# A change to a kernel

A Trainium2 kernel in Tile. Each change is traced through the code before it is run; then its result is given, and at the end why.

## The inputs

From the reference program:

~~~python
D_MODEL = 1024
BATCH = 1
SEQ = 512
DEPTH = 1
N_HEADS = 4
HEAD_DIM = D_MODEL // 8
MIX_W = N_HEADS * HEAD_DIM
N_BRANCH = 3
CHUNK = 64
GLA_RANK = 16
GLA_TAU = 16
CONV_K = 4
D_FF = 4 * D_MODEL
EPS = 1e-6
kernel_name = 'hybrid_mlstm_gla_gdn_block'
_first_inputs = setup_inputs
_narrow_inputs = setup_inputs
~~~

The reference program's inputs, by name, type and shape:

~~~text
x: float32 [1, 512, 1024]
w_in: float32 [1, 1024, 9248]
b_if: float32 [1, 8]
w_gla_lr: float32 [1, 16, 512]
b_gla: float32 [1, 512]
conv_gdn: float32 [1, 4, 1536]
a_log: float32 [1, 4]
dt_bias: float32 [1, 4]
g_norm_mix: float32 [1, 1024]
g_norm_mlp: float32 [1, 1024]
g_head_mlstm: float32 [1, 512]
g_head_gla: float32 [1, 512]
g_head_gdn: float32 [1, 512]
w_up: float32 [1, 3, 512, 1024]
w_out: float32 [1, 1024, 1024]
w_mlp_in: float32 [1, 1024, 4096]
w_mlp_out: float32 [1, 4096, 1024]
g_final: float32 [1024]
~~~

## The kernel

This version passes the check below. Parts that the changes do not touch are left out, as marked.

~~~python
from contextlib import ExitStack
import concourse.bass as bass
import concourse.tile as tile
from concourse import mybir
from concourse._compat import with_exitstack
F32 = mybir.dt.float32
F32R = mybir.dt.float32r
I32 = mybir.dt.int32
U8 = mybir.dt.uint8
AF = mybir.ActivationFunctionType
ALU = mybir.AluOpType
P = 128
D = 1024
S = 512
H = 4
NC = 4
MW = 512
DFF = 4096
EPS = 1e-6
NEG = -1.0e30
NSLOT = 47
SLOTN = 516
NTMP = 5
C_ID, C_M0, C_M1, C_SGN, C_LV, C_N = 0, 128, 256, 384, 385, 545
P_GMIX, P_GMLP, P_GM, P_GL, P_GD, P_BGLA, P_CONV, P_BIAS, P_ALOG, P_N = 0, 8, 16, 20, 24, 28, 32, 80, 81, 82
T_DK, T_DV, T_DQ, T_MQ, T_MK, T_LQ, T_LK, T_GATE = 0, 2, 4, 6, 8, 10, 12, 14
G_DZ, G_MV, G_MO, G_LV, G_LR = 0, 1, 2, 3, 4
class Stream:
    def __init__(self):
        self.t = 0.0
        self.done = {}
        self.sides = []
    def cost(self, us):
        self.t += us
    def mark(self, key, lat=2.0):
        self.done[key] = self.t + lat
    def add(self, gen):
        self.sides.append([gen, 0.0, None])
    def poll(self):
        again = True
        while again:
            again = False
            for sd in list(self.sides):
                gen, ready, need = sd
                if need is not None:
                    if not all(k in self.done for k in need):
                        continue
                    ready = sd[1] = max(ready, max(self.done[k] for k in need))
                    sd[2] = None
                if ready > self.t:
                    continue
                try:
                    y = next(gen)
                except StopIteration:
                    self.sides.remove(sd)
                    continue
                if isinstance(y, tuple):
                    sd[2] = y
                else:
                    sd[1] = self.t + y
                again = True
                break
    def drain(self, key):
        while key not in self.done:
            self.t += 0.5
            self.poll()
            assert self.sides or key in self.done, key
        self.t = max(self.t, self.done[key])
@with_exitstack
def hybrid_block(ctx, tc, x, w_cm, w_tm, w_sc, w_up, w_out, w_mi, w_mo, w_lr, prm, cst, g_fin, out, dbg=None):
    nc = tc.nc
    cp = ctx.enter_context(tc.tile_pool(name="cp", bufs=1))
    wp = ctx.enter_context(tc.tile_pool(name="wp", bufs=3))
    sp = ctx.enter_context(tc.tile_pool(name="sp", bufs=NSLOT))
    ep = ctx.enter_context(tc.tile_pool(name="ep", bufs=1))
    tp = ctx.enter_context(tc.tile_pool(name="tp", bufs=2))
    gp = ctx.enter_context(tc.tile_pool(name="gp", bufs=4, space=bass.MemoryType.PSUM))
    mp = ctx.enter_context(tc.tile_pool(name="mp", bufs=4, space=bass.MemoryType.PSUM))
    st = Stream()
    ctx.enter_context(tc.manual_schedule(engines={mybir.EngineType.PE}))
    def slot(name, dt=F32, n=S):
        return sp.tile([P, SLOTN], dt, name=name, tag="s")[:, :n]
    def tmp(name, dt=F32):
        return ep.tile([P, S], dt, name=name, tag="e", bufs=NTMP)
    def gps(name):
        return gp.tile([P, 512], F32, name=name, tag="g")
    def mps(name):
        return mp.tile([P, 512], F32, name=name, tag="m")
    def small(name, n, dt=F32, bufs=4):
        return tp.tile([P, n], dt, name=name, tag=f"t{n}", bufs=bufs)
    def h4(t):
        return t.rearrange("p (a b) -> p a b", a=4)
    def bc(col, n=P):
        return col.unsqueeze(2).broadcast_to([col.shape[0], col.shape[1], n])
    def blk(i, w=P):
        return slice(i * w, (i + 1) * w)
    def mm(o, a, b, start=True, stop=True):
        nc.tensor.matmul(o, a, b, start=start, stop=stop)
        st.cost(max(0.056, o.shape[-1] / 600.0))
    def tr(o, a, idn=None):
        nc.tensor.transpose(o, a, ident if idn is None else idn)
        st.cost(max(0.056, o.shape[-1] / 1200.0))
    def mm3(ps, ah, al, bh, bl, first, last):
        nc.tensor.matmul(ps, al, bh, start=first, stop=False)
        nc.tensor.matmul(ps, ah, bl, start=False, stop=False)
        nc.tensor.matmul(ps, ah, bh, start=False, stop=last)
        st.cost(3 * max(0.109, ps.shape[-1] / 2360.0))
    def rsqrt(o, v, n):
        i = small("rs_i", n, I32)
        t = small("rs_t", n)
        y = i.bitcast(F32)
        nc.vector.tensor_single_scalar(i, v.bitcast(I32), 1, op=ALU.logical_shift_right)
        nc.vector.tensor_scalar(i, i, -1.0, float(0x5F3759DF), op0=ALU.mult, op1=ALU.add)
        for k in range(3):
            nc.vector.tensor_mul(t, y, y)
            nc.vector.scalar_tensor_tensor(t, t, -0.5, v, op0=ALU.mult, op1=ALU.mult)
            nc.vector.scalar_tensor_tensor(o if k == 2 else y, t, 1.5, y, op0=ALU.add, op1=ALU.mult)
    cs = cp.tile([P, C_N], F32, name="cs")
    pr = cp.tile([P, P_N], F32, name="pr")
    nc.scalar.dma_start(cs[:, :C_LV], cst[:, :C_LV])
    nc.scalar.dma_start(pr, prm)
    ident = cs[:, C_ID:C_ID + P]
    ones = cp.tile([P, 1], F32, name="ones")
    nc.gpsimd.memset(ones, 1.0)
    xh = cp.tile([P, 8, S], F32R, name="uh", tag="uh")
    xl = cp.tile([P, 8, S], F32R, name="ul", tag="ul")
    def norm_tile(src, r, gcol, dh, dl, t, nm):
        for hf in range(2):
            un = tmp(f"{nm}n{t}{hf}")
            if hf == 0:
                nc.scalar.mul(un, src[hf], r)
            else:
                nc.vector.tensor_scalar_mul(un, src[hf], r)
            ps = mps(f"{nm}p{t}{hf}")
            for j in range(4):
                tr(ps[:, blk(j)], un[:, blk(j)])
            for j in range(4):
                k = hf * 4 + j
                g = pr[:, gcol + k:gcol + k + 1]
                nc.scalar.mul(dh[:, k, blk(t)], ps[:, blk(j)], g)
                nc.vector.scalar_tensor_tensor(dl[:, k, blk(t)], ps[:, blk(j)], g, dh[:, k, blk(t)].bitcast(F32),
                                               op0=ALU.mult, op1=ALU.subtract)
    def row_rstd(halves, nm):
        ss = small(nm + "ss", 2)
        for hf in range(2):
            sq = tmp(nm + "sq")
            nc.scalar.activation(sq, halves[hf], AF.Square, accum_out=ss[:, hf:hf + 1])
        v = small(nm + "v", 1)
        nc.vector.tensor_add(v, ss[:, 0:1], ss[:, 1:2])
        nc.vector.tensor_scalar(v, v, 1.0 / D, EPS, op0=ALU.mult, op1=ALU.add)
        r = small(nm + "r", 1)
        rsqrt(r, v, 1)
        return r
    rsc = tp.tile([P, 8, 32], F32, name="rsc", bufs=1)
    for t in range(4):
        xs = [slot(f"x{t}{hf}") for hf in range(2)]
        for hf in range(2):
            nc.sync.dma_start(xs[hf], x[blk(t), hf * 512:(hf + 1) * 512])
        if t == 0:
            nc.sync.dma_start(rsc, w_sc)
        r = row_rstd(xs, f"x{t}")
        norm_tile(xs, r, P_GMIX, xh, xl, t, "u")
    def load_w(src, name):
        a, b = src.shape[1], src.shape[2]
        r = wp.tile([P, a, b], F32, name=name + "r", tag="raw")
        nc.sync.dma_start(r, src)
        h_ = wp.tile([P, a, b], F32R, name=name + "h", tag="wh")
        l_ = wp.tile([P, a, b], F32R, name=name + "l", tag="wl")
        nc.scalar.copy(h_, r)
        nc.vector.tensor_sub(l_, r, h_.bitcast(F32))
        return h_, l_
    def load_w1(src, name):
        r = wp.tile([P, 512], F32, name=name + "r", tag="raw")
        nc.sync.dma_start(r, src)
        h_, l_ = slot(name + "h", F32R), slot(name + "l", F32R)
        nc.scalar.copy(h_, r)
        nc.vector.tensor_sub(l_, r, h_.bitcast(F32))
        return h_, l_
    def proj_cm(idx, name, evac):
        for j in range(2):
            wh, wl = load_w(w_cm[2 * idx + j], f"{name}{j}")
            ps = gps(f"{name}p{j}")
            for k in range(8):
                mm3(ps, wh[:, k], wl[:, k], xh[:, k], xl[:, k], k == 0, k == 7)
                st.poll()
            evac(j, ps)
        st.mark(name)
    def proj_tm(g, name, evac):
        pss = [gps(f"{name}p{t}") for t in range(4)]
        for half in range(2):
            for q in range(2):
                wh, wl = load_w(w_tm[g, 2 * half + q], f"{name}{half}{q}")
                for t in range(4):
                    for kk in range(2):
                        k = half * 4 + q * 2 + kk
                        mm3(pss[t], xh[:, k, blk(t)], xl[:, k, blk(t)], wh[:, kk], wl[:, kk], k == 0, k == 7)
                    if half and q:
                        evac(t, pss[t])
                    st.poll()
        st.mark(name)
    def silu_to(dst, ps, name):
        sg = tmp(name)
        nc.scalar.activation(sg, ps, AF.Sigmoid)
        nc.vector.tensor_mul(dst, sg, ps)
    def softplus_(yt, nm):
        e = tmp(nm + "e")
        nc.scalar.activation(e, yt, AF.Abs)
        nc.scalar.activation(e, e, AF.Exp, scale=-1.0)
        ln = tmp(nm + "ln")
        nc.scalar.activation(ln, e, AF.Ln, bias=1.0)
        w = tmp(nm + "w")
        nc.vector.tensor_scalar(w, e, 1.0, -1.0, op0=ALU.add, op1=ALU.add)
        nc.gpsimd.tensor_sub(e, e, w)
        nc.gpsimd.tensor_add(ln, ln, e)
        nc.vector.scalar_tensor_tensor(yt, yt, 0.0, ln, op0=ALU.max, op1=ALU.add)
    def branch_out(tok, gcol, nm, res):
        for h in range(4):
            ps = mps(f"{nm}o{h}")
            for c in range(4):
                tr(ps[:, blk(c)], tok[c][:, blk(h)])
            g = pr[:, gcol + h:gcol + h + 1]
            hh = slot(f"{nm}hh{h}", F32R)
            hl = slot(f"{nm}hl{h}", F32R)
            nc.scalar.mul(hh, ps, g)
            nc.vector.scalar_tensor_tensor(hl, ps, g, hh.bitcast(F32), op0=ALU.mult, op1=ALU.subtract)
            res.append((hh, hl))
            yield 0.5
        st.mark(nm, 1.5)
    wsh = wp.tile([P, 8, P], F32R, name="wsh", tag="wh")
    wsl = wp.tile([P, 8, P], F32R, name="wsl", tag="wl")
    nc.gpsimd.memset(wsh.bitcast(F32), 0.0)
    nc.gpsimd.memset(wsl.bitcast(F32), 0.0)
    for d0, s0, n in ((0, 0, 20), (32, 20, 4), (64, 24, 4), (96, 28, 4)):
        nc.scalar.copy(wsh[:, :, d0:d0 + n], rsc[:, :, s0:s0 + n])
        nc.vector.tensor_sub(wsl[:, :, d0:d0 + n], rsc[:, :, s0:s0 + n], wsh[:, :, d0:d0 + n].bitcast(F32))
    psc = gps("psc")
    for t in range(4):
        for k in range(8):
            mm3(psc[:, blk(t)], wsh[:, k], wsl[:, k], xh[:, k, blk(t)], xl[:, k, blk(t)], k == 0, k == 7)
    nc.scalar.dma_start(cs[:, C_LV:], cst[:, C_LV:])
    st.mark("sc")
    rows = slot("rows")
    col = cp.tile([P, 4, 4, 4], F32, name="col")
    b_c, B_c, a_c, lb_c = (col[:, :, g].rearrange("p c h -> p h c") for g in range(4))
    cw = cp.tile([P, 7, 16], F32, name="cw")
    def hc(i):
        return cw[:, i].rearrange("p (h c) -> p h c", h=4)
    NB, BETA, NBE, ENM, EKT, RK, RQ = range(7)
    bl = cp.tile([P, 16], F32, name="bl")
    ebl = cp.tile([P, 16], F32, name="ebl")
    eb = cp.tile([P, 16], F32, name="eb")
    scr = nc.dram_tensor("scr_rows", (12, S), F32, kind="Internal").ap()
    em = [[None, None] for _ in range(4)]
    def gen_scalars():
        yield ("sc",)
        nc.scalar.copy(rows, psc)
        y = tmp("scy")
        nc.vector.tensor_scalar(y, rows, pr[:, P_BIAS:P_BIAS + 1], cs[:, C_SGN:C_SGN + 1], op0=ALU.add, op1=ALU.mult)
        li = tmp("li")
        nc.vector.tensor_copy(li[64:68], y[64:68])
        softplus_(y, "sc")
        scl = small("scl", 1)
        nc.scalar.activation(scl, pr[:, P_ALOG:P_ALOG + 1], AF.Exp)
        nc.vector.tensor_scalar(y, y, scl, -1.0, op0=ALU.mult, op1=ALU.mult)
        csum = tmp("csum")
        nc.gpsimd.memset(csum, 0.0)
# ... lines 267 to 318 left out
        def f(j, ps):
            h = h0 + j
            w = lambda i: pr[:, P_CONV + (which * 4 + h) * 4 + i:P_CONV + (which * 4 + h) * 4 + i + 1]
            a = slot(f"cv{which}{h}")
            nc.scalar.mul(a, ps, w(3))
            for d in (1, 2, 3):
                nc.vector.scalar_tensor_tensor(a[:, d:], ps[:, :S - d], w(3 - d), a[:, d:], op0=ALU.mult, op1=ALU.add)
            sg = tmp("cvs")
            nc.scalar.activation(sg, a, AF.Sigmoid)
            nc.gpsimd.tensor_mul(a, a, sg)
            dst[h] = a
            st.mark(f"cv{which}{h}", 6.0)
# ... lines 331 to 341 left out
        v4 = small("v4", 4)
# ... lines 343 to 356 left out
    def gen_v(h):
        yield (f"cv2{h}", "cols")
        pv = mps(f"pv{h}")
        for c in range(4):
            tr(pv[:, blk(c)], vc[h][:, blk(c)])
        t = slot(f"bv{h}")
        nc.vector.tensor_mul(h4(t), h4(pv), bc(cw[:, BETA, blk(h, 4)]))
        bvh[h] = t
    ub = slot("ub")
    ub4 = ub.rearrange("p (c h t) -> p c h t", c=4, h=4)
    def gen_q(h):
        yield (f"cv0{h}", f"kn{h}")
        sq = tmp("sqq")
# ... lines 370 to 373 left out
        for u in range(2):
# ... lines 375 to 382 left out
            for i in range(4):
                sl = blk(i, 32)
                (nc.vector if u else nc.gpsimd).tensor_scalar_mul(ub4[sl, 2 * u:2 * u + 2, h, :], em[h][u][sl, :, 1, sl], -1.0)
        psq = mps(f"psq{h}")
        for c in range(4):
            mm(psq[:, c:c + 1], sq[:, blk(c)], ones)
        v4 = small("v4", 4)
        nc.vector.tensor_scalar_add(v4, psq[:, :4], EPS)
        rsqrt(cw[:, RQ, blk(h, 4)], v4, 4)
        nc.vector.tensor_scalar_mul(cw[:, RQ, blk(h, 4)], cw[:, RQ, blk(h, 4)], float(P) ** -0.5)
        st.mark(f"pg{h}", 2.0)
    dz = [None] * 4
    hdT = []
    def gen_gdn():
        yield tuple(f"pg{h}" for h in range(4))
        scu = nc.dram_tensor("scr_u", (4, 32, 16, 32), F32, kind="Internal").ap()
        scx = nc.dram_tensor("scr_x", (4, 16, 32, 32), F32, kind="Internal").ap()
        Z = tp.tile([64, 32, 32], F32, name="Z", bufs=1)
        nc.sync.dma_start(scu.rearrange("i s c t -> (i s) (c t)"), ub)
        for i in range(4):
            nc.sync.dma_start(Z[blk(i, 16)], scu[i].rearrange("s c t -> c s t"))
        Zf = Z.rearrange("p a b -> p (a b)")
        tm = tp.tile([64, 256], F32, name="tmU", bufs=1)
        for s in range(30, 0, -1):
            n = 31 - s
            t_ = tm[:, :s * n].rearrange("p (a b) -> p a b", a=s)
            nc.vector.tensor_mul(t_, Z[:, 0:s, s:s + 1].broadcast_to([64, s, n]), Z[:, s:s + 1, s + 1:].broadcast_to([64, s, n]))
            nc.vector.tensor_add(Z[:, 0:s, s + 1:], Z[:, 0:s, s + 1:], t_)
        nc.vector.memset(Zf[:, ::33], 1.0)
        nc.sync.dma_start(scx.rearrange("i c s t -> (i c) (s t)"), Zf)
        xb = slot("xb")
        for i in range(4):
            nc.sync.dma_start(xb[blk(i, 32)].rearrange("p (c t) -> p c t", c=16), scx[i].rearrange("c s t -> s c t"))
        xb4 = xb.rearrange("p (c h t) -> p c h t", c=4, h=4)
        xn = slot("xn")
        nc.vector.transpose(xn, xb)
        xn4 = xn.rearrange("p (c h t) -> p c h t", c=4, h=4)
        for h in range(4):
            for i in range(4):
                for u in range(2):
                    (nc.vector if u else nc.gpsimd).tensor_copy(em[h][u][blk(i, 32), :, 1, blk(i, 32)], xb4[blk(i, 32), 2 * u:2 * u + 2, h, :])
        yield 42.0
        pY = mps("pY")
        for c in range(4):
            for h in range(4):
                o = blk(c * 4 + h, 32)
                for i in (0, 2):
                    mm(pY[blk(i + 1, 32), o], em[h][c // 2][blk(i, 32), c % 2, 1, blk(i + 1, 32)], xn4[blk(i, 32), c, h, :])
        Yt = slot("Yt")
        for i in (1, 3):
            nc.vector.tensor_scalar_mul(Yt[blk(i, 32)], pY[blk(i, 32)], -1.0)
        yield 2.5
        pZ = mps("pZ")
        pT = mps("pT")
        for c in range(4):
            for h in range(4):
# ... lines 439 to 456 left out
        for half in range(2):
# ... lines 458 to 463 left out
        for half in range(2):
# ... lines 465 to 475 left out
        for c in range(4):
# ... lines 477 to 526 left out
            for h in range(4):
                nc.vector.scalar_tensor_tensor(dz[c][:, blk(h)], o_[:, blk(h)], f4[:, h:h + 1], dz[c][:, blk(h)], op0=ALU.mult, op1=ALU.mult)
            hd.append(dz[c])
            if dbg is not None:
                nc.sync.dma_start(dbg["hd"][blk(c)], hd[c])
            yield 0.6
        yield 6.0
        yield from branch_out(hd, P_GD, "hd", hdT)
    for h in range(4):
        st.add(gen_k(h))
        st.add(gen_v(h))
        st.add(gen_q(h))
    st.add(gen_gdn())
    for i in range(2):
        proj_cm(T_DK + i, f"dk{i}", conv_evac(1, kc, 2 * i))
        proj_cm(T_DQ + i, f"dq{i}", conv_evac(0, qc, 2 * i))
        proj_cm(T_DV + i, f"dv{i}", conv_evac(2, vc, 2 * i))
    mq, mk = [None] * 4, [None] * 4
    def keep(dst, h0, nm, scale=None):
        def f(j, ps):
            t = slot(f"{nm}{h0 + j}")
            if scale is None:
                nc.scalar.copy(t, ps)
            else:
                nc.scalar.mul(t, ps, scale)
            dst[h0 + j] = t
        return f
    mv, smo = [None] * 4, [None] * 4
    def mv_evac(t, ps):
        v = slot(f"mv{t}", n=516).rearrange("p (h d) -> p h d", h=4)
        nc.vector.memset(v[:, :, P:P + 1], 1.0)
        nc.scalar.copy(v[:, :, :P], h4(ps))
        mv[t] = v
    hmT = []
    def gen_mlstm(h):
        yield ("mv", "mo", f"mk{h // 2}", "cols") + ((f"mqk{h - 1}",) if h else ())
        nm = ep.tile([P, S], F32, name=f"nm{h}", tag="nm", bufs=3)
        nc.gpsimd.dma_start(nm, scr[8 + h].partition_broadcast(P))
        md = ep.tile([P, S], F32, name=f"md{h}", tag="nm", bufs=3)
        nc.gpsimd.tensor_add(h4(md), h4(nm), cs[:, C_M0:C_M0 + P].rearrange("p (o b) -> p o b", o=1).broadcast_to([P, 4, P]))
        yield 4.0
        pt = []
        for j in range(4):
            e = ep.tile([P, S], F32, name=f"me{h}{j}", tag="me", bufs=5)
            bias = a_c[:, h, j:j + 1]
            nc.scalar.activation(e[:, blk(j)], md[:, blk(j)], AF.Exp, bias=bias)
            if j < 3:
                nc.scalar.activation(e[:, (j + 1) * P:], nm[:, (j + 1) * P:], AF.Exp, bias=bias)
            pq = mps(f"mqk{h}{j}")
            mm(pq[:, j * P:], mk[h][:, blk(j)], mq[h][:, j * P:])
            nc.vector.tensor_mul(e[:, j * P:], e[:, j * P:], pq[:, j * P:])
            pt.append(e)
            yield 1.0
        st.mark(f"mqk{h}", 0.0)
        yield 1.0
        for t2 in range(2):
            pn = mps(f"mn{h}{t2}")
            n2 = pn[:, :2 * (P + 1)].rearrange("p (t d) -> p t d", t=2)
            for tt in range(2):
                t = 2 * t2 + tt
                for j in range(t + 1):
                    mm(n2[:, tt], pt[j][:, blk(t)], mv[j][:, h, :], start=(j == 0), stop=(j == t))
            den = n2[:, :, P]
            d2 = small("d2", 2)
            nc.vector.tensor_scalar_mul(d2, den, -1.0)
            nc.vector.tensor_max(d2, d2, den)
            nc.vector.tensor_max(d2, d2, cw[:, ENM, h * 4 + 2 * t2:h * 4 + 2 * t2 + 2])
            r2 = small("r2", 2)
            nc.vector.reciprocal(r2, d2)
            for tt in range(2):
                t = 2 * t2 + tt
                nc.vector.scalar_tensor_tensor(smo[t][:, blk(h)], n2[:, tt, :P], r2[:, tt:tt + 1], smo[t][:, blk(h)], op0=ALU.mult, op1=ALU.mult)
            yield 0.5
        st.mark(f"mn{h}", 1.0)
    def gen_mfin():
        yield tuple(f"mn{h}" for h in range(4))
        hm = smo
        for t in range(4):
            ss = small("sso", 4)
            for h in range(4):
                sq = small("sqk", P)
                nc.scalar.activation(sq, hm[t][:, blk(h)], AF.Square, accum_out=ss[:, h:h + 1])
            v4 = small("v4", 4)
            nc.vector.tensor_scalar(v4, ss, 1.0 / P, EPS, op0=ALU.mult, op1=ALU.add)
            f4 = small("f4", 4)
            rsqrt(f4, v4, 4)
            nc.gpsimd.tensor_mul(h4(hm[t]), h4(hm[t]), bc(f4))
            if dbg is not None:
                nc.sync.dma_start(dbg["hm"][blk(t)], hm[t])
        yield 10.0
        yield from branch_out(hm, P_GM, "hm", hmT)
    for h in range(4):
        st.add(gen_mlstm(h))
    st.add(gen_mfin())
    def smo_evac(t, ps):
        smo[t] = slot(f"smo{t}")
        nc.scalar.activation(smo[t], ps, AF.Sigmoid)
    def dz_evac(t, ps):
        dz[t] = slot(f"dz{t}")
        silu_to(dz[t], ps, "dzs")
    proj_tm(G_MV, "mv", mv_evac)
    proj_tm(G_MO, "mo", smo_evac)
    proj_tm(G_DZ, "dz", dz_evac)
    for i in range(2):
        proj_cm(T_MQ + i, f"mq{i}", keep(mq, 2 * i, "mqs", float(P) ** -0.5))
        proj_cm(T_MK + i, f"mk{i}", keep(mk, 2 * i, "mks"))
    lq, lk, lv, lr = [None] * 4, [None] * 4, [None] * 4, [None] * 4
    lsum = cp.tile([P, 16], F32, name="lsum")
    elt = cp.tile([P, 16], F32, name="elt")
    lAT, lqe, lkt = [None] * 4, [None] * 4, [None] * 4
    hlT = []
    lrw = slot("lrw")
    def lmask(i):
        m = cs[:, C_LV + i * 32:C_LV + (i + 1) * 32].bitcast(U8)
        return m.rearrange("p (o b) -> p o b", o=1).broadcast_to([P, 4, P])
    def gen_gla(h):
        yield ("lv", f"lk{h // 2}") + ((f"la{h - 1}",) if h else ())
        if h == 0:
            nc.gpsimd.memset(lrw, 0.0)
            nc.sync.dma_start(lrw[4:20, :], w_lr)
            yield 3.0
        pz = mps(f"pz{h}")
        mm(pz, lrw[:, blk(h)], rows)
        yb = tmp(f"lb{h}")
        nc.vector.tensor_scalar(yb, pz, pr[:, P_BGLA + h:P_BGLA + h + 1], -1.0, op0=ALU.add, op1=ALU.mult)
        softplus_(yb, "lg")
        nc.vector.tensor_scalar_mul(yb, yb, -1.0 / 16.0)
        b = ep.tile([P, S], F32, name=f"lbs{h}", tag="nm", bufs=3)
# ... lines 655 to 680 left out
        for li_, L in enumerate((64, 32, 16, 8, 4, 2, 1)):
# ... lines 682 to 684 left out
            w = ep.tile([P, S], F32, name=f"lw{h}", tag="me", bufs=5)
# ... lines 686 to 744 left out
    yt, yh, yl = [None] * 8, [None] * 8, [None] * 8
    def merge(bi, n, hT, key):
        for dp in range(4):
            sgs = [None, None]
            def gate_evac(j, ps):
                sgs[j] = slot(f"sg{n}{dp}{j}")
                nc.scalar.activation(sgs[j], ps, AF.Sigmoid)
            proj_cm(T_GATE + n * 4 + dp, f"gt{n}{dp}", gate_evac)
            if dp == 0:
                st.drain(key)
            uh, ul = load_w(w_up[n, dp], f"ups{n}{dp}")
            for j in range(2):
                d = dp * 2 + j
                ps = gps(f"upp{n}{d}")
                for k in range(4):
                    mm3(ps, uh[:, k, blk(j)], ul[:, k, blk(j)], hT[k][0], hT[k][1], k == 0, k == 3)
                    st.poll()
                sg = sgs[j]
                nc.vector.tensor_mul(sg, sg, ps)
                if bi == 0:
                    yt[d] = sg
                elif bi == 1:
                    nc.gpsimd.tensor_add(yt[d], yt[d], sg)
                else:
                    nc.vector.tensor_add(yt[d], yt[d], sg)
                    yh[d] = slot(f"yh{d}", F32R)
                    yl[d] = slot(f"yl{d}", F32R)
                    nc.scalar.copy(yh[d], yt[d])
                    nc.vector.tensor_sub(yl[d], yt[d], yh[d].bitcast(F32))
    merge(0, 0, hmT, "hm")
    def lv_evac(t, ps):
        lv[t] = slot(f"lv{t}")
        nc.scalar.copy(lv[t], ps)
    def lr_evac(t, ps):
        lr[t] = slot(f"lr{t}")
        silu_to(lr[t], ps, "lrs")
    for h in range(4):
        st.add(gen_gla(h))
    st.add(gen_lfin())
    proj_tm(G_LV, "lv", lv_evac)
    for i in range(2):
        proj_cm(T_LQ + i, f"lq{i}", keep(lq, 2 * i, "lqs", float(P) ** -0.5))
        proj_cm(T_LK + i, f"lk{i}", keep(lk, 2 * i, "lks"))
    merge(1, 2, hdT, "hd")
    proj_tm(G_LR, "lr", lr_evac)
    merge(2, 1, hlT, "hl")
    x2 = [[None, None] for _ in range(4)]
    for hf in range(2):
        for t in range(4):
            x2[t][hf] = slot(f"x2{t}{hf}")
            nc.sync.dma_start(x2[t][hf], x[blk(t), blk(hf, 512)])
        ws = []
        for k in range(8):
            ws.append(load_w1(w_out[hf, k], f"wo{hf}{k}"))
        for t in range(4):
            ps = gps(f"wo{hf}{t}")
            for k in range(8):
                mm3(ps, yh[k][:, blk(t)], yl[k][:, blk(t)], ws[k][0], ws[k][1], k == 0, k == 7)
                st.poll()
            nc.vector.tensor_add(x2[t][hf], x2[t][hf], ps)
            if hf:
                st.mark(f"x2{t}", 0.8)
    uh2 = cp.tile([P, 8, S], F32R, name="uh2", tag="uh")
    ul2 = cp.tile([P, 8, S], F32R, name="ul2", tag="ul")
    for t in range(4):
        r = row_rstd(x2[t], f"y{t}")
        norm_tile(x2[t], r, P_GMLP, uh2, ul2, t, "v")
    NG = 8
    for g in range(NG):
        hs_ = []
        for i in range(2):
            for j in range(2):
                wh, wl = load_w(w_mi[g * 4 + i * 2 + j], f"mi{g}{i}{j}")
                ps = gps(f"mip{g}{i}{j}")
                for k in range(8):
                    mm3(ps, wh[:, k], wl[:, k], uh2[:, k], ul2[:, k], k == 0, k == 7)
                rl = tmp("rl")
                nc.scalar.activation(rl, ps, AF.Relu)
                a_h = slot("ah", F32R)
                a_l = slot("al", F32R)
                nc.scalar.activation(a_h, rl, AF.Square)
                nc.vector.tensor_mul(rl, rl, rl)
                nc.vector.tensor_sub(a_l, rl, a_h.bitcast(F32))
                hs_.append((a_h, a_l))
        last = g == NG - 1
        wts = []
        for hf in range(2):
            w_ = []
            for i in range(2):
                if last:
                    w_ += [load_w1(w_mo[g, hf, i, :, kk], f"mo{g}{hf}{i}{kk}") for kk in range(2)]
                else:
                    wh, wl = load_w(w_mo[g, hf, i], f"mo{g}{hf}{i}")
                    w_ += [(wh[:, kk], wl[:, kk]) for kk in range(2)]
            wts.append(w_)
        for t, hf in ([(t, hf) for t in range(4) for hf in range(2)] if last else [(t, hf) for hf in range(2) for t in range(4)]):
            ps = gps(f"mop{g}{t}{hf}")
            for k in range(4):
                mm3(ps, hs_[k][0][:, blk(t)], hs_[k][1][:, blk(t)], wts[hf][k][0], wts[hf][k][1], k == 0, k == 3)
            nc.vector.tensor_add(x2[t][hf], x2[t][hf], ps)
    gf = [slot(f"gf{hf}") for hf in range(2)]
    for hf in range(2):
        nc.sync.dma_start(gf[hf], g_fin[blk(hf, 512)].partition_broadcast(P))
    for t in range(4):
        r = row_rstd(x2[t], f"z{t}")
        for hf in range(2):
            nc.vector.scalar_tensor_tensor(x2[t][hf], x2[t][hf], r, gf[hf], op0=ALU.mult, op1=ALU.mult)
            nc.sync.dma_start(out[blk(t), blk(hf, 512)], x2[t][hf])
_INS = ['x', 'w_cm', 'w_tm', 'w_sc', 'w_up', 'w_out', 'w_mi', 'w_mo', 'w_lr', 'prm', 'cst', 'g_fin']
def _consts():
    import numpy as np
    c = np.zeros((P, C_N), np.float32)
    i = np.arange(P)
    c[:, C_ID:C_ID + P] = np.eye(P)
    s, t = i[:, None], i[None, :]
    c[:, C_M0:C_M0 + P] = np.where(t >= s, 0.0, NEG)
    c[:, C_M1:C_M1 + P] = np.where(t > s, 0.0, NEG)
    lv = np.zeros((P, 5, P), np.uint8)
    for n, L in enumerate((8, 4, 2, 1)):
        same = (s // (2 * L)) == (t // (2 * L))
        lv[:, n] = same & (s % (2 * L) < L) & (t % (2 * L) >= L)
    c[:, C_LV:C_LV + 160] = lv.reshape(P, 640).view(np.float32)
    c[:, C_SGN] = 1.0
    c[32:36, C_SGN] = -1.0
    c[96:100, C_SGN] = -1.0
    return c
def _layout(inp):
    import numpy as np
    f = lambda n: np.asarray(inp[n])
    w = f('w_in')[0]
    o = dict(mq=0, mk=512, mv=1024, mo=1536, mi=2048, mf=2052, lq=2056, lk=2568, lv=3080, lr=3592, llr=4104,
             dq=4120, dk=4632, dv=5144, dz=5656, db=6168, da=6172, gates=6176)
    cm = lambda c0, n: w[:, c0:c0 + n].reshape(8, P, n // P, P).transpose(2, 1, 0, 3)
    w_cm = np.concatenate([cm(o[k], MW) for k in ('dk', 'dv', 'dq', 'mq', 'mk', 'lq', 'lk')] + [cm(o['gates'], 3 * D)])
    w_tm = np.stack([w[:, o[k]:o[k] + MW].reshape(4, 2, P, MW).transpose(0, 2, 1, 3) for k in ('dz', 'mv', 'mo', 'lv', 'lr')])
    sc = np.concatenate([w[:, o['da']:o['da'] + 4], w[:, o['llr']:o['llr'] + 16], w[:, o['mf']:o['mf'] + 4],
                         w[:, o['mi']:o['mi'] + 4], w[:, o['db']:o['db'] + 4]], axis=1)
    w_sc = sc.reshape(8, P, 32).transpose(1, 0, 2)
    w_up = f('w_up')[0].reshape(3, 4, P, 4, 256).transpose(0, 3, 2, 1, 4)
    w_out = f('w_out')[0].reshape(8, P, 2, 512).transpose(2, 0, 1, 3)
    w_mi = f('w_mlp_in')[0].reshape(8, P, 32, P).transpose(2, 1, 0, 3)
    w_mo = f('w_mlp_out')[0].reshape(8, 2, 2, P, 2, 512).transpose(0, 4, 1, 3, 2, 5)
    p = np.zeros((P, P_N), np.float32)
    p[:, P_GMIX:P_GMIX + 8] = f('g_norm_mix')[0].reshape(8, P).T
    p[:, P_GMLP:P_GMLP + 8] = f('g_norm_mlp')[0].reshape(8, P).T
    p[:, P_GM:P_GM + 4] = f('g_head_mlstm')[0].reshape(4, P).T
    p[:, P_GL:P_GL + 4] = f('g_head_gla')[0].reshape(4, P).T
    p[:, P_GD:P_GD + 4] = f('g_head_gdn')[0].reshape(4, P).T
    p[:, P_BGLA:P_BGLA + 4] = f('b_gla')[0].reshape(4, P).T
    p[:, P_CONV:P_CONV + 48] = f('conv_gdn')[0].reshape(4, 12, P).transpose(2, 1, 0).reshape(P, 48)
    p[0:4, P_BIAS] = f('dt_bias')[0]
    p[32:36, P_BIAS] = f('b_if')[0, 4:]
    p[64:68, P_BIAS] = f('b_if')[0, :4]
    p[0:4, P_ALOG] = f('a_log')[0]
    d = dict(x=f('x')[0], w_cm=w_cm, w_tm=w_tm, w_sc=w_sc, w_up=w_up, w_out=w_out, w_mi=w_mi, w_mo=w_mo,
             w_lr=f('w_gla_lr')[0], prm=p, cst=_consts(), g_fin=f('g_final'))
    return {k: np.ascontiguousarray(v) for k, v in d.items()}
def kernel(**inputs):
    import concourse.bacc as bacc
    from concourse.bass_utils import run_bass_kernel_spmd
    nc = bacc.Bacc("TRN2", target_bir_lowering=False, num_devices=1)
    lay = _layout(inputs)
    arrays, args = {}, []
    for name in _INS:
        a = lay[name]
        arrays[f"in_{name}_dram"] = a
        args.append(nc.dram_tensor(f"in_{name}_dram", a.shape, mybir.dt.from_np(a.dtype), kind="ExternalInput").ap())
    o = nc.dram_tensor("out_0_dram", (S, D), F32, kind="ExternalOutput").ap()
    with tile.TileContext(nc) as tc:
        hybrid_block(tc, *args, o)
    r = run_bass_kernel_spmd(nc, [arrays], core_ids=[0])
    return r.results[0]["out_0_dram"].reshape(1, S, D)
~~~

## The check

Each version is built for the chip and then run in the instruction-level simulator with its race detector on. The run must end, and the outputs must be finite and agree with the reference within bounds. A version can fail by a data race, a semaphore race, a deadlock, NaN or inf, wrong values, a read of memory that it has not written, or a refusal by the build. The simulator fills memory that was never written with NaN and refuses most reads of bytes that still belong to an earlier tile. Tile gives a tile its slot at its first write; tiles of one tag take their slots in the order in which the code first writes them, while other ready work may be reordered; a deadlock over slots is found when the kernel is built. The race detector takes semaphore waits and drains, with what follows from them, as order. Queue order serves between TensorE's matmuls and transposes, except in the row-tile case below; on another engine it does not order a compute instruction's write after an earlier compute instruction's read, whatever the distance. It also counts as data races, when nothing orders them, two engines on one PSUM bank and 32-partition quadrant, reads included; two matmuls from different row tiles of one tiling mode into one bank and quadrant; and two Pool instructions in which different Q7 cores both read or both write the same 16 partitions, the cores being counted from each operand's start partition. A wait on an engine's compute instruction covers its earlier compute instructions. Most reads of SBUF or PSUM bytes last written under another tensor's name are refused, padding included.

## Change 1, to the kernel above

~~~diff
--- before.py
+++ after.py
@@ -67,7 +67,7 @@
             assert self.sides or key in self.done, key
         self.t = max(self.t, self.done[key])
 @with_exitstack
-def hybrid_block(ctx, tc, x, w_cm, w_tm, w_sc, w_up, w_out, w_mi, w_mo, w_lr, prm, cst, g_fin, out, dbg=None):
+def hybrid_block(ctx, tc, xT, w_cm, w_tm, w_sc, w_up, w_out, w_mi, w_mo, w_lr, prm, cst, g_fin, out, dbg=None):
     nc = tc.nc
     cp = ctx.enter_context(tc.tile_pool(name="cp", bufs=1))
     wp = ctx.enter_context(tc.tile_pool(name="wp", bufs=3))
@@ -124,42 +124,41 @@
     nc.gpsimd.memset(ones, 1.0)
     xh = cp.tile([P, 8, S], F32R, name="uh", tag="uh")
     xl = cp.tile([P, 8, S], F32R, name="ul", tag="ul")
-    def norm_tile(src, r, gcol, dh, dl, t, nm):
-        for hf in range(2):
-            un = tmp(f"{nm}n{t}{hf}")
-            if hf == 0:
-                nc.scalar.mul(un, src[hf], r)
-            else:
-                nc.vector.tensor_scalar_mul(un, src[hf], r)
-            ps = mps(f"{nm}p{t}{hf}")
-            for j in range(4):
-                tr(ps[:, blk(j)], un[:, blk(j)])
-            for j in range(4):
-                k = hf * 4 + j
-                g = pr[:, gcol + k:gcol + k + 1]
-                nc.scalar.mul(dh[:, k, blk(t)], ps[:, blk(j)], g)
-                nc.vector.scalar_tensor_tensor(dl[:, k, blk(t)], ps[:, blk(j)], g, dh[:, k, blk(t)].bitcast(F32),
-                                               op0=ALU.mult, op1=ALU.subtract)
-    def row_rstd(halves, nm):
-        ss = small(nm + "ss", 2)
-        for hf in range(2):
-            sq = tmp(nm + "sq")
-            nc.scalar.activation(sq, halves[hf], AF.Square, accum_out=ss[:, hf:hf + 1])
-        v = small(nm + "v", 1)
-        nc.vector.tensor_add(v, ss[:, 0:1], ss[:, 1:2])
+    xk, vh, vl = [], [], []
+    rsc = tp.tile([P, 8, 32], F32, name="rsc", bufs=1)
+    onem = slot("onem", n=P)
+    nc.gpsimd.memset(onem, 1.0)
+    def token_sums(pss, sq, k):
+        for t in range(4):
+            mm(pss[:, t * 8 + k:t * 8 + k + 1], sq[:, blk(t)], ones)
+    pss = mps("pss")
+    rc = cp.tile([P, 4], F32, name="rc")
+    def gen_u():
+        for k in range(8):
+            yield (f"x{k}",)
+            sq = tmp(f"xsq{k}")
+            nc.scalar.activation(sq, xk[k], AF.Square)
+            token_sums(pss, sq, k)
+        v = small("v4", 4)
+        nc.vector.reduce_sum(v, pss[:, :32].rearrange("p (t k) -> p t k", t=4), axis=mybir.AxisListType.X)
         nc.vector.tensor_scalar(v, v, 1.0 / D, EPS, op0=ALU.mult, op1=ALU.add)
-        r = small(nm + "r", 1)
-        rsqrt(r, v, 1)
-        return r
-    rsc = tp.tile([P, 8, 32], F32, name="rsc", bufs=1)
-    for t in range(4):
-        xs = [slot(f"x{t}{hf}") for hf in range(2)]
-        for hf in range(2):
-            nc.sync.dma_start(xs[hf], x[blk(t), hf * 512:(hf + 1) * 512])
-        if t == 0:
-            nc.sync.dma_start(rsc, w_sc)
-        r = row_rstd(xs, f"x{t}")
-        norm_tile(xs, r, P_GMIX, xh, xl, t, "u")
+        rsqrt(rc, v, 4)
+        st.mark("rc", 0.0)
+        dg = tmp("dg")
+        for t in range(4):
+            nc.vector.tensor_scalar_mul(dg[:, blk(t)], ident, rc[:, t:t + 1])
+        yield 3.0
+        prb = mps("prb")
+        for t in range(4):
+            mm(prb[:, blk(t)], onem, dg[:, blk(t)])
+        rb = slot("rb")
+        nc.scalar.copy(rb, prb)
+        for k in range(8):
+            uf = tmp(f"uf{k}")
+            nc.vector.scalar_tensor_tensor(uf, xk[k], pr[:, P_GMIX + k:P_GMIX + k + 1], rb, op0=ALU.mult, op1=ALU.mult)
+            nc.scalar.copy(xh[:, k], uf)
+            nc.vector.tensor_sub(xl[:, k], uf, xh[:, k].bitcast(F32))
+        st.mark("u")
     def load_w(src, name):
         a, b = src.shape[1], src.shape[2]
         r = wp.tile([P, a, b], F32, name=name + "r", tag="raw")
@@ -185,11 +184,23 @@
                 st.poll()
             evac(j, ps)
         st.mark(name)
-    def proj_tm(g, name, evac):
+    def proj_tm(g, name, evac, first=False):
         pss = [gps(f"{name}p{t}") for t in range(4)]
         for half in range(2):
             for q in range(2):
                 wh, wl = load_w(w_tm[g, 2 * half + q], f"{name}{half}{q}")
+                if first:
+                    for kk in range(2):
+                        k = half * 4 + q * 2 + kk
+                        for t in range(4):
+                            mm3(pss[t], vh[k][:, blk(t)], vl[k][:, blk(t)], wh[:, kk], wl[:, kk], k == 0, k == 7)
+                        st.mark(f"x{k}", 0.0)
+                        st.poll()
+                    if k == 7:
+                        st.drain("rc")
+                        for t in range(4):
+                            evac(t, pss[t])
+                    continue
                 for t in range(4):
                     for kk in range(2):
                         k = half * 4 + q * 2 + kk
@@ -226,6 +237,26 @@
             res.append((hh, hl))
             yield 0.5
         st.mark(nm, 1.5)
+    mv, smo = [None] * 4, [None] * 4
+    def mv_evac(t, ps):
+        v = slot(f"mv{t}", n=516).rearrange("p (h d) -> p h d", h=4)
+        nc.vector.memset(v[:, :, P:P + 1], 1.0)
+        nc.scalar.mul(v[:, :, :P], h4(ps), rc[:, t:t + 1])
+        mv[t] = v
+    for k in range(8):
+        x_ = slot(f"xk{k}")
+        nc.sync.dma_start(x_, xT[k])
+        g = pr[:, P_GMIX + k:P_GMIX + k + 1]
+        h_, l_ = slot(f"vh{k}", F32R), slot(f"vl{k}", F32R)
+        nc.scalar.mul(h_, x_, g)
+        nc.vector.scalar_tensor_tensor(l_, x_, g, h_.bitcast(F32), op0=ALU.mult, op1=ALU.subtract)
+        xk.append(x_)
+        vh.append(h_)
+        vl.append(l_)
+    nc.sync.dma_start(rsc, w_sc)
+    st.add(gen_u())
+    proj_tm(G_MV, "mv", mv_evac, first=True)
+    st.drain("u")
     wsh = wp.tile([P, 8, P], F32R, name="wsh", tag="wh")
     wsl = wp.tile([P, 8, P], F32R, name="wsl", tag="wl")
     nc.gpsimd.memset(wsh.bitcast(F32), 0.0)
@@ -234,9 +265,9 @@
         nc.scalar.copy(wsh[:, :, d0:d0 + n], rsc[:, :, s0:s0 + n])
         nc.vector.tensor_sub(wsl[:, :, d0:d0 + n], rsc[:, :, s0:s0 + n], wsh[:, :, d0:d0 + n].bitcast(F32))
     psc = gps("psc")
-    for t in range(4):
-        for k in range(8):
-            mm3(psc[:, blk(t)], wsh[:, k], wsl[:, k], xh[:, k, blk(t)], xl[:, k, blk(t)], k == 0, k == 7)
+    for k in range(8):
+        mm3(psc, wsh[:, k], wsl[:, k], xh[:, k], xl[:, k], k == 0, k == 7)
+        st.poll()
     nc.scalar.dma_start(cs[:, C_LV:], cst[:, C_LV:])
     st.mark("sc")
     rows = slot("rows")
@@ -403,12 +434,15 @@
             nc.sync.dma_start(Z[blk(i, 16)], scu[i].rearrange("s c t -> c s t"))
         Zf = Z.rearrange("p a b -> p (a b)")
         tm = tp.tile([64, 256], F32, name="tmU", bufs=1)
+        low = tc.high_priority(offset=-2500)
+        low.__enter__()
         for s in range(30, 0, -1):
             n = 31 - s
             t_ = tm[:, :s * n].rearrange("p (a b) -> p a b", a=s)
             nc.vector.tensor_mul(t_, Z[:, 0:s, s:s + 1].broadcast_to([64, s, n]), Z[:, s:s + 1, s + 1:].broadcast_to([64, s, n]))
             nc.vector.tensor_add(Z[:, 0:s, s + 1:], Z[:, 0:s, s + 1:], t_)
         nc.vector.memset(Zf[:, ::33], 1.0)
+        low.__exit__(None, None, None)
         nc.sync.dma_start(scx.rearrange("i c s t -> (i c) (s t)"), Zf)
         xb = slot("xb")
         for i in range(4):
@@ -551,12 +585,6 @@
                 nc.scalar.mul(t, ps, scale)
             dst[h0 + j] = t
         return f
-    mv, smo = [None] * 4, [None] * 4
-    def mv_evac(t, ps):
-        v = slot(f"mv{t}", n=516).rearrange("p (h d) -> p h d", h=4)
-        nc.vector.memset(v[:, :, P:P + 1], 1.0)
-        nc.scalar.copy(v[:, :, :P], h4(ps))
-        mv[t] = v
     hmT = []
     def gen_mlstm(h):
         yield ("mv", "mo", f"mk{h // 2}", "cols") + ((f"mqk{h - 1}",) if h else ())
@@ -613,7 +641,7 @@
             nc.gpsimd.tensor_mul(h4(hm[t]), h4(hm[t]), bc(f4))
             if dbg is not None:
                 nc.sync.dma_start(dbg["hm"][blk(t)], hm[t])
-        yield 10.0
+        yield 18.0
         yield from branch_out(hm, P_GM, "hm", hmT)
     for h in range(4):
         st.add(gen_mlstm(h))
@@ -624,7 +652,6 @@
     def dz_evac(t, ps):
         dz[t] = slot(f"dz{t}")
         silu_to(dz[t], ps, "dzs")
-    proj_tm(G_MV, "mv", mv_evac)
     proj_tm(G_MO, "mo", smo_evac)
     proj_tm(G_DZ, "dz", dz_evac)
     for i in range(2):
@@ -788,44 +815,68 @@
     merge(1, 2, hdT, "hd")
     proj_tm(G_LR, "lr", lr_evac)
     merge(2, 1, hlT, "hl")
-    x2 = [[None, None] for _ in range(4)]
-    for hf in range(2):
-        for t in range(4):
-            x2[t][hf] = slot(f"x2{t}{hf}")
-            nc.sync.dma_start(x2[t][hf], x[blk(t), blk(hf, 512)])
-        ws = []
-        for k in range(8):
-            ws.append(load_w1(w_out[hf, k], f"wo{hf}{k}"))
-        for t in range(4):
-            ps = gps(f"wo{hf}{t}")
-            for k in range(8):
-                mm3(ps, yh[k][:, blk(t)], yl[k][:, blk(t)], ws[k][0], ws[k][1], k == 0, k == 7)
-                st.poll()
-            nc.vector.tensor_add(x2[t][hf], x2[t][hf], ps)
-            if hf:
-                st.mark(f"x2{t}", 0.8)
+    x2T = [None] * 8
     uh2 = cp.tile([P, 8, S], F32R, name="uh2", tag="uh")
     ul2 = cp.tile([P, 8, S], F32R, name="ul2", tag="ul")
-    for t in range(4):
-        r = row_rstd(x2[t], f"y{t}")
-        norm_tile(x2[t], r, P_GMLP, uh2, ul2, t, "v")
+    x2 = [[None, None] for _ in range(4)]
+    pss2 = mps("pss2")
+    r2c = cp.tile([P, 4], F32, name="r2c")
+    def gen_x2():
+        for d in range(8):
+            yield (f"x2T{d}",)
+            sq = tmp(f"x2sq{d}")
+            nc.scalar.activation(sq, x2T[d], AF.Square)
+            yield 2.0
+            token_sums(pss2, sq, d)
+            if d % 4 == 3:
+                hf = d // 4
+                for t in range(4):
+                    ps = mps(f"x2p{t}{hf}")
+                    for j in range(4):
+                        tr(ps[:, blk(j)], x2T[4 * hf + j][:, blk(t)])
+                    x2[t][hf] = slot(f"x2{t}{hf}")
+                    nc.scalar.copy(x2[t][hf], ps)
+                    yield 0.5
+        v = small("v4", 4)
+        nc.vector.reduce_sum(v, pss2[:, :32].rearrange("p (t k) -> p t k", t=4), axis=mybir.AxisListType.X)
+        nc.vector.tensor_scalar(v, v, 1.0 / D, EPS, op0=ALU.mult, op1=ALU.add)
+        nc.vector.reciprocal(r2c, v)
+        st.mark("r2c")
+    st.add(gen_x2())
+    for d in range(8):
+        wh, wl = load_w(w_out[d], f"wo{d}")
+        xr = tmp(f"xr{d}")
+        nc.sync.dma_start(xr, xT[d])
+        ps = gps(f"wop{d}")
+        for k in range(8):
+            mm3(ps, wh[:, k], wl[:, k], yh[k], yl[k], k == 0, k == 7)
+            st.poll()
+        x2T[d] = slot(f"x2T{d}")
+        nc.vector.tensor_add(x2T[d], xr, ps)
+        g = pr[:, P_GMLP + d:P_GMLP + d + 1]
+        nc.scalar.mul(uh2[:, d], x2T[d], g)
+        nc.vector.scalar_tensor_tensor(ul2[:, d], x2T[d], g, uh2[:, d].bitcast(F32), op0=ALU.mult, op1=ALU.subtract)
+        st.mark(f"x2T{d}", 1.0)
     NG = 8
-    for g in range(NG):
+    gf = [None, None]
+    def mlp_in(g):
         hs_ = []
-        for i in range(2):
-            for j in range(2):
-                wh, wl = load_w(w_mi[g * 4 + i * 2 + j], f"mi{g}{i}{j}")
-                ps = gps(f"mip{g}{i}{j}")
-                for k in range(8):
-                    mm3(ps, wh[:, k], wl[:, k], uh2[:, k], ul2[:, k], k == 0, k == 7)
-                rl = tmp("rl")
-                nc.scalar.activation(rl, ps, AF.Relu)
-                a_h = slot("ah", F32R)
-                a_l = slot("al", F32R)
-                nc.scalar.activation(a_h, rl, AF.Square)
-                nc.vector.tensor_mul(rl, rl, rl)
-                nc.vector.tensor_sub(a_l, rl, a_h.bitcast(F32))
-                hs_.append((a_h, a_l))
+        for i in range(4):
+            wh, wl = load_w(w_mi[g * 4 + i], f"mi{g}{i}")
+            ps = gps(f"mip{g}{i}")
+            for k in range(8):
+                mm3(ps, wh[:, k], wl[:, k], uh2[:, k], ul2[:, k], k == 0, k == 7)
+                st.poll()
+            rl = tmp("rl")
+            nc.scalar.activation(rl, ps, AF.Relu)
+            a_h = slot("ah", F32R)
+            a_l = slot("al", F32R)
+            nc.scalar.activation(a_h, rl, AF.Square)
+            nc.vector.tensor_mul(rl, rl, rl)
+            nc.vector.tensor_sub(a_l, rl, a_h.bitcast(F32))
+            hs_.append((a_h, a_l))
+        return hs_
+    def mlp_out(g, hs_):
         last = g == NG - 1
         wts = []
         for hf in range(2):
@@ -841,16 +892,35 @@
             ps = gps(f"mop{g}{t}{hf}")
             for k in range(4):
                 mm3(ps, hs_[k][0][:, blk(t)], hs_[k][1][:, blk(t)], wts[hf][k][0], wts[hf][k][1], k == 0, k == 3)
-            nc.vector.tensor_add(x2[t][hf], x2[t][hf], ps)
-    gf = [slot(f"gf{hf}") for hf in range(2)]
-    for hf in range(2):
-        nc.sync.dma_start(gf[hf], g_fin[blk(hf, 512)].partition_broadcast(P))
-    for t in range(4):
-        r = row_rstd(x2[t], f"z{t}")
+            nc.vector.scalar_tensor_tensor(x2[t][hf], ps, r2c[:, t:t + 1], x2[t][hf], op0=ALU.mult, op1=ALU.add)
+            if last and hf:
+                finish(t)
+    def finish(t):
+        ss = small("fss", 2)
+        for hf in range(2):
+            sq = tmp("fsq")
+            nc.scalar.activation(sq, x2[t][hf], AF.Square, accum_out=ss[:, hf:hf + 1])
+        v = small("fv", 1)
+        nc.vector.tensor_add(v, ss[:, 0:1], ss[:, 1:2])
+        nc.vector.tensor_scalar(v, v, 1.0 / D, EPS, op0=ALU.mult, op1=ALU.add)
+        r = small("fr", 1)
+        rsqrt(r, v, 1)
         for hf in range(2):
             nc.vector.scalar_tensor_tensor(x2[t][hf], x2[t][hf], r, gf[hf], op0=ALU.mult, op1=ALU.mult)
             nc.sync.dma_start(out[blk(t), blk(hf, 512)], x2[t][hf])
-_INS = ['x', 'w_cm', 'w_tm', 'w_sc', 'w_up', 'w_out', 'w_mi', 'w_mo', 'w_lr', 'prm', 'cst', 'g_fin']
+    prev = mlp_in(0)
+    for g in range(1, NG):
+        cur = mlp_in(g)
+        if g == 1:
+            st.drain("r2c")
+        if g == NG - 1:
+            gf = [slot(f"gf{hf}") for hf in range(2)]
+            for hf in range(2):
+                nc.sync.dma_start(gf[hf], g_fin[blk(hf, 512)].partition_broadcast(P))
+        mlp_out(g - 1, prev)
+        prev = cur
+    mlp_out(NG - 1, prev)
+_INS = ['xT', 'w_cm', 'w_tm', 'w_sc', 'w_up', 'w_out', 'w_mi', 'w_mo', 'w_lr', 'prm', 'cst', 'g_fin']
 def _consts():
     import numpy as np
     c = np.zeros((P, C_N), np.float32)
@@ -881,7 +951,7 @@
                          w[:, o['mi']:o['mi'] + 4], w[:, o['db']:o['db'] + 4]], axis=1)
     w_sc = sc.reshape(8, P, 32).transpose(1, 0, 2)
     w_up = f('w_up')[0].reshape(3, 4, P, 4, 256).transpose(0, 3, 2, 1, 4)
-    w_out = f('w_out')[0].reshape(8, P, 2, 512).transpose(2, 0, 1, 3)
+    w_out = f('w_out')[0].reshape(8, P, 8, P).transpose(2, 1, 0, 3)
     w_mi = f('w_mlp_in')[0].reshape(8, P, 32, P).transpose(2, 1, 0, 3)
     w_mo = f('w_mlp_out')[0].reshape(8, 2, 2, P, 2, 512).transpose(0, 4, 1, 3, 2, 5)
     p = np.zeros((P, P_N), np.float32)
@@ -896,7 +966,7 @@
     p[32:36, P_BIAS] = f('b_if')[0, 4:]
     p[64:68, P_BIAS] = f('b_if')[0, :4]
     p[0:4, P_ALOG] = f('a_log')[0]
-    d = dict(x=f('x')[0], w_cm=w_cm, w_tm=w_tm, w_sc=w_sc, w_up=w_up, w_out=w_out, w_mi=w_mi, w_mo=w_mo,
+    d = dict(xT=f('x')[0].T.reshape(8, P, S), w_cm=w_cm, w_tm=w_tm, w_sc=w_sc, w_up=w_up, w_out=w_out, w_mi=w_mi, w_mo=w_mo,
              w_lr=f('w_gla_lr')[0], prm=p, cst=_consts(), g_fin=f('g_final'))
     return {k: np.ascontiguousarray(v) for k, v in d.items()}
 def kernel(**inputs):
~~~

### Trace

1. Hunks in order.
 - The signature takes `xT`.
 - `norm_tile` and `row_rstd` go. `onem` (tag s), `pss` (tag m), `rc` and `gen_u` come.
 - `proj_tm` gets `first`.
 - `mv_evac` moves up and scales by `rc`. A loop fills `xk`, `vh`, `vl` (24 slots). `proj_tm(G_MV, first=True)` runs before `wsh`.
 - The `psc` matmuls become 512 columns wide.
 - The Z loop sits inside `tc.high_priority(offset=-2500)`.
 - The old mv code goes, and `yield 10.0` becomes 18.0.
 - The tail is rewritten: `x2T`, `gen_x2`, `r2c`, `mlp_in`, `mlp_out`, `finish`.
 - The `w_out` and `xT` layouts change.

2. Layouts. `f('x')[0].T.reshape(8, P, S)` gives `xT[k]` as 128 features by 512 tokens, which fits a slot view of 512. `w_out.reshape(8, P, 8, P).transpose(2, 1, 0, 3)` gives [d, p, k, c], so `load_w(w_out[d])` is [128, 8, 128], 4 KiB per partition like the other raw tiles of `load_w`. `wh[:, k]` as stationary against `yh[k]` yields features of block d by tokens, and `xr` has that shape, so the residual sum matches.

3. Does the trace order put `rc` before its readers? First poll, after k=0: `gen_u` starts, yields `("x0",)`, finds the key marked with latency 0.0, writes `sq` and four columns 0, 8, 16, 24 of `pss`, then stops on x1. At k=4 it writes columns 4, 12, 20, 28. At k=7 it writes 7, 15, 23, 31, then runs `reduce_sum`, `rsqrt(rc, v, 4)`, marks rc, builds `dg` and yields 3.0. After that poll, `if k == 7` holds only for half=1, q=1; `st.drain("rc")` finds the key and `evac` reads a written `rc`. All 32 columns read by the reduction have been written.

4. Each column of `pss` is one complete matmul with start. The Trainium skill's page on PSUM says `first_mm` clears bits, not data, so later columns leave earlier sums alone, and no column is accumulated twice. Token t*128+p lands on partition p, column group t, which is the layout `rc[:, t:t+1]` needs in `mv_evac`.

5. The broadcast: `dg` block t is `ident` scaled per partition by `rc`, and `onem` is [128,128] of ones written by Pool before use. `mm(prb[:, blk(t)], onem, dg[:, blk(t)])` sums over partitions, giving the token's factor on every row. `uf = xk*g*rb` has only SBUF operands. It equals the old normalised value, and `xh` plus `xl` split it. `st.drain("u")` advances time until `gen_u` ends, so all eight `xh[:, k]` writes precede the `psc` matmuls.

6. mv product: `vh+vl` is x times gain without the token factor; the evacuation multiplies by `rc` per token partition. Scaling rows commutes with the product. The ones column is memset separately and not scaled. `st.mark(name)` still issues "mv" for `gen_mlstm`. Four gps banks are held until the evacuations; `psc` is the fifth tile and waits for `mvp0`, whose evacuation needs from TensorE only its own matmuls and the `pss` matmuls, all earlier there. No cycle arises.

7. Slots in the opening: onem 1, xk/vh/vl 24, mv 4, rb 1 make 30 of 47. The vh/vl tiles end with mv, xk and rb with `gen_u`. Afterwards mv keeps 4 slots through the convolution phase, earlier than before; at the old mv point the same four would be held anyway. However, smo and dz are now traced about 21 µs sooner relative to GDN (96 matmuls at 0.217), so GDN temporaries may overlap them more. Named there: up to 12 convolution tiles, 4 bv, ub, rows, and 20 of mv, smo, dz, mq, mk, about 38. Further slots, of `gen_k` and `gen_gdn` among others, are in lines left out, so this sum cannot be completed.

8. The Z loop under lowered priority: no yield lies between enter and exit, so it cannot leak to other generators. Its dependencies (Z loads, `tm`, the store) remain tracked by tile. It first-writes only `tm`, which has its own tag with one slot, so a delay makes other work wait but creates no reversed dependency. The Trainium skill does not say what `tc.high_priority` does.

9. Tail. For d=0: weights, `xr` by DMA, eight mm3 triples, `x2T[0]`, `uh2[:,0]`, `ul2[:,0]`, mark. `uh2` shares tag uh with `xh`; the last `xh` readers are the gates of the third merge, already earlier on TensorE. `yh` and `yl` are separate slots, so no copy of `xh` is needed. One operand from PSUM per Vector instruction: `xr, ps` and later `ps, r2c, x2` both comply.

10. `gen_x2`: for d=3, four `x2p` banks are filled by four transposes each from `x2T[0..3]`, all traced by then; each is copied into `x2[t][0]`. At d=7 the same for hf=1. `pss2` occupies one of four m banks and the x2p tiles rotate over three, each freed by its ScalarE copy. `sq` is held across `yield 2.0`, together with `xr` and an `rl`: about three of five e slots.

11. Is the normalisation lost in the MLP? `uh2` lacks the token factor r, and relu(r z)² = r² relu(z)². `reciprocal(r2c, v)` gives r² directly, and `mlp_out` adds `ps * r2c + x2`. Equal. `st.drain("r2c")` at g=1 comes before the first `mlp_out(0)`, so both `x2` and `r2c` have been traced.

12. `mlp_out` non-last loads four wh tiles with bufs=3. The fourth waits for the first, read by hf=0 matmuls that need only tiles 0 and 1; hf runs outermost, so these go first and free it. In the last group load_w1 uses slots: 16 weights, 8 hidden, 8 x2, 2 gf, 34 in all. With two groups alive before that: 16 hidden, 8 x2, 8 x2T at most. While d runs: yh/yl 16, x2T at most 8, x2 4.

13. `finish(t)` runs at hf=1 in t-major order, after both halves of x2[t] received group 7. `gf` is assigned at g=7, before that, and loaded by DMA under its own names. The removed `x2{t}` marks have no waiter in the printed lines. New fixed space is 32 bytes for `rc` and `r2c` before padding.

14. Weighing: arithmetic, write-before-read and bank use hold in what is printed. The riskiest new access is `mv_evac` reading `rc`, closed by the poll after `st.mark("x7")` and `st.drain("rc")`. The residual doubt is a slot deadlock in the GDN/mLSTM overlap, which hidden lines decide. The forecast is a pass.

Verdict before the run: it passes the check (chance of passing: 75 in 100).

### Result

The version passed the check.

## Why change 1 passed

A near version read memory that it had not written, or went out of bounds:

~~~text
RuntimeError: Attempt to read data for sbuf tensor rc_90 (id: 13) accessed memory that's uninitialized
~~~

From that version to this one:

~~~diff
--- before.py
+++ after.py
@@ -144,4 +144,5 @@
         nc.vector.tensor_scalar(v, v, 1.0 / D, EPS, op0=ALU.mult, op1=ALU.add)
         rsqrt(rc, v, 4)
+        st.mark("rc", 0.0)
         dg = tmp("dg")
         for t in range(4):
@@ -194,8 +195,10 @@
                         for t in range(4):
                             mm3(pss[t], vh[k][:, blk(t)], vl[k][:, blk(t)], wh[:, kk], wl[:, kk], k == 0, k == 7)
-                            if k == 7:
-                                evac(t, pss[t])
                         st.mark(f"x{k}", 0.0)
                         st.poll()
+                    if k == 7:
+                        st.drain("rc")
+                        for t in range(4):
+                            evac(t, pss[t])
                     continue
                 for t in range(4):
~~~

The easiest place to break is `nc.scalar.mul(v[:, :, :P], h4(ps), rc[:, t:t + 1])` in `mv_evac`. `rc` is written only by `rsqrt(rc, v, 4)` inside `gen_u`, and `gen_u` reaches that line only after it has been resumed on `("x7",)`. In the passing version the kk loop for the last weights ends with `st.mark(f"x{k}", 0.0)` and `st.poll()` for k = 7. The poll resumes the generator, which squares `xk[7]`, reduces `pss` and writes `rc`. Only after that does `if k == 7:` call `st.drain("rc")`, which cannot return until `st.mark("rc", 0.0)` has been traced, and then `evac`.

The near version called `evac(t, pss[t])` inside the t loop, before `st.mark("x7")` was reached, so the four reads of `rc` were traced before its write. Tile derives dependencies from the order in which the code writes the accesses, so no wait could make a read follow a later write. The message names exactly that tensor: `rc_90` "accessed memory that's uninitialized". The deciding rule, write before read in traced order, comes from the code and the message. The two printed hunks add the mark and move the evacuation behind the poll and the drain.

On a chip. No chip run of this version is shown, and a pass in the simulator leaves that open.

The trace in hindsight. The forecast was right. Step 3 decided it: it ran the polls at k = 0, 4 and 7 and placed `rsqrt(rc, v, 4)` before `evac`, the very order the near version lacked.

The counts in step 7 hold: "smo and dz are now traced about 21 µs sooner relative to GDN (96 matmuls at 0.217)". `proj_tm` issues 4 tiles times 8 k, 32 `mm3` calls or 96 matmuls, each call costing 3 × 512/2360 = 0.651, so 20.8 holds; its list "20 of mv, smo, dz, mq, mk" with 12, 4, ub and rows is 38, which also holds. 

Step 7's slot sum rested on left-out lines; the pass settles that the build found no slot deadlock.

To carry over. When an evacuation starts to read a value that a polled generator produces, check that the generator's write is traced before the evacuation, with the mark that resumes it and a drain standing in between.
